# A change to a kernel

A Trainium2 kernel in raw Bass. Each change is traced through the code before it is run; then its result is given, and at the end why.

## The inputs

From the reference program:

~~~python
D_MODEL = 1024
BATCH = 1
SEQ = 256
DEPTH = 2
EPS = 1e-6
M_HEADS = 4
M_DH = D_MODEL // 8
M_W = M_HEADS * M_DH
M_CHUNK = 128
CONV_K = 4
B_HEADS = 8
B_DH = D_MODEL // 16
B_W = B_HEADS * B_DH
MOBA_BLOCK = 256
MOBA_TOPK = 3
MOBA_QCHUNK = 64
C_HEADS = 8
C_DH = D_MODEL // 16
C_VDH = 2 * C_DH
C_W = C_HEADS * C_VDH
C_QBLOCK = 128
PEER_HEADS = 8
PEER_NKEYS = 128
PEER_N = PEER_NKEYS * PEER_NKEYS
PEER_DK = 256
PEER_TOPK = 16
PEER_TOK_CHUNK = 128
IN_EVEN = 4 * M_W + 2 * M_HEADS + 3 * B_W
MIX_EVEN = M_W + B_W
IN_ODD = 4 * C_HEADS * C_DH + C_HEADS * C_VDH
N_EVEN = (DEPTH + 1) // 2
N_ODD = DEPTH // 2
DEPTH_2 = 1
HEAD_DIM = 64
MEM_LEN = 256
GRID_W = 64
NA_HEADS = D_MODEL // (2 * HEAD_DIM)
NA_WIN_ROWS = 8
NA_WIN_COLS = 16
DIL_PAIRS = ((128, 1), (512, 4), (2048, 16))
DIL_GROUPS = len(DIL_PAIRS)
DIL_HEADS_PER_GROUP = D_MODEL // (4 * HEAD_DIM)
DIL_HEADS = DIL_GROUPS * DIL_HEADS_PER_GROUP
DIL_BLOCK = 128
MEM_HEADS = 4
T5_BUCKETS = 32
T5_MAX_DIST = 1024
def setup_inputs(seed=0):
    out = dict(first_inputs(seed))
    for name, value in second_inputs(seed + 1).items():
        if name != "x":
            out[name + "_2"] = value
    return out
def setup_inputs(seed=0):
    import zlib
    import numpy as np
    out = dict(_drawn_inputs(seed))
    spreads = {}
    factors = {'norm_mix_g': 2.987,
     'ev_igate_b': 8.0,
     'ev_mnorm_g': 2.896,
     'ev_qn_g': 3.937,
     'ev_kn_g': 5.23,
     'od_qn_g': 4.071,
     'od_kn_g': 3.066,
     'g_mix_2': 2.908,
     'qk_gain_2': 3.791,
     't5_table_2': 3.173,
     'g_mem_2': 8.0,
     'b_r1_2': 50.44,
     'b_r2_2': 27.112,
     'od_onorm_g': 3.363,
     'na_rpb_2': 5.596,
     'g_ffn_2': 8.0}
    for name, (base, spread) in spreads.items():
        noise = np.random.default_rng([zlib.crc32(name.encode()), seed]).standard_normal(out[name].shape)
        drawn = base * np.exp(spread * noise) if base else spread * noise
        out[name] = jnp.asarray(drawn.astype(out[name].dtype))
    for name, factor in factors.items():
        out[name] = (out[name] * factor).astype(out[name].dtype)
    return out
~~~

## The kernel

This version passes the check below. Parts that the changes do not touch are left out, as marked.

~~~python
import math
from contextlib import ExitStack
import numpy as np
import concourse.bass as bass
from concourse import mybir
F32 = mybir.dt.float32
U32 = mybir.dt.uint32
ALU = mybir.AluOpType
ACT = mybir.ActivationFunctionType
AX = mybir.AxisListType
P = 128
D = 1024
S = 256
T = S // P
KT = D // P
# ... lines 16 to 23 left out
GRID_W, NA_KR, NA_KC = 64, 15, 31
# ... lines 25 to 43 left out
C_ID, C_DIST, C_MASKT, C_NAM, C_BLK, C_IOTA = 0, 128, 512, 768, 832, 960
# ... lines 45 to 49 left out
G_EVQ, G_EVK, G_ODQ, G_ODK, G_NAQ, G_NAK, G_DLQ, G_DLK, G_MMQ, G_MMK = range(10)
# ... lines 51 to 83 left out
def weight_stream():
# ... lines 85 to 95 left out
    def vec(n):
# ... lines 97 to 136 left out
def attention_segments(stage, v):
# ... lines 138 to 144 left out
        for i, (qt, kt, b, bias, val) in enumerate(parts):
            segs.append(dict(u=u, i=i, q=qt[b:b + 64, :], k=kt[b:b + 64, :], bias=bias, v=val, first=i == 0,
                             last=i == len(parts) - 1, keys=(P, S) if bias[0] == "alibi" else (S, S)))
    if stage == "moba":
        for h in range(B_HEADS):
            qt, base = head(8, h)
            kt, _ = head(12, h)
            bias = ("alibi", [dist[:, (1 - t) * P:(1 - t) * P + (t + 1) * P] for t in range(T)], -slope(h))
            unit(4 + h // 2, base, [(qt, kt, base, bias, (v["zn"], 1024 + 64 * h))])
    if stage == "block2":
        for h in range(NA_HEADS):
            qt, base = head(0, h)
            kt, _ = head(4, h)
            bias = ("add", [na_bias[:, h, (2 - 2 * t) * GRID_W:(2 - 2 * t) * GRID_W + S] for t in range(T)])
# ... lines 159 to 172 left out
def program(nc, a, out):
    ctx = ExitStack()
    with ctx:
        ctx.enter_context(nc.allow_non_contiguous_dma(reason="small parameter columns"))
        def sb(name, shape, dt=F32):
            return ctx.enter_context(nc.sbuf_tensor(name, shape, dt))
        def sem(name):
            return ctx.enter_context(nc.semaphore(name))
# ... lines 181 to 190 left out
        work = arena[:, 30720:32768]
# ... lines 192 to 195 left out
        gains = cst[:, C_GAIN:C_GAIN + 10]
# ... lines 197 to 205 left out
        eps = sb("eps", [P, 1])
# ... lines 207 to 212 left out
        ident = cst[:, C_ID:C_ID + P]
# ... lines 214 to 218 left out
        blk = cst[:, C_BLK:C_BLK + P]
# ... lines 220 to 237 left out
        def zt2(c):
            b, c = (zbuf, c) if c < 16 else (mod, c - 16)
            return b[:, c * S:(c + 2) * S]
        zn = zbuf[:, 4096:4096 + T * 1536].rearrange("p (t n) -> p t n", t=T)
        gp = ctx.enter_context(nc.psum_tensor("gp", [P, 2, 512], F32))
        sp_ = ctx.enter_context(nc.psum_tensor("scores", [P, 2, 512], F32))
        tp = ctx.enter_context(nc.psum_tensor("turned", [P, 2, 512], F32))
# ... lines 245 to 254 left out
        gemm_moved = sem("gemm_moved")
# ... lines 256 to 261 left out
        turn_moved = sem("turn_moved")
        qk_sq = sem("qk_sq")
        qk_sum = sem("qk_sum")
        qk_root = sem("qk_root")
        qk_inv = sem("qk_inv")
        qk_spread = sem("qk_spread")
        qk_done = sem("qk_done")
# ... lines 269 to 289 left out
        gates_c = sem("gates_c")
        mm_s = sem("ml_scores")
        mm_b = sem("ml_bcast")
        mm_arg = sem("ml_arg")
        mm_exp = sem("ml_exp")
# ... lines 295 to 300 stand in the diff
        hn_rt = sem("hn_rt")
        keys_in = sem("keys_in")
        scale_ready = sem("scale_ready")
        keys_t = sem("keys_t")
# ... lines 305 to 354 left out
        mem_in = sem("mem_in")
# ... lines 356 to 386 left out
        phase_slots = {}
        for n, (name, _, _) in enumerate(slots):
            phase_slots.setdefault(name, []).append(n)
        vec_slots = phase_slots["vec"]
        turns_of = dict(ada=(2, 0, 3, 1), vec=(2, 3), lead=(0, 1), last=(2, 3, 1, 0))
        place, before, use, taken, held = [], [], [], {}, [0] * RING
# ... lines 393 to 416 left out
        def group_end(n):
            return group_of[n, len(slots[n][2]) - 1] + 1
        def slot_free(engine, n):
            if n in vec_slots:
                engine.wait_ge(acc_done, vec_slots.index(n) + 1)
            else:
                engine.wait_ge(gemm_done, group_end(n))
# ... lines 424 to 436 left out
        att = {s: attention_segments(s, views) for s in ("moba", "block2")}
        seg_base, unit_base, nsegs, nunits = {}, {}, 0, 0
        for s_name in ("moba", "block2"):
# ... lines 440 to 442 left out
        LAG = {"moba": 3, "block2": 5}
# ... lines 444 to 447 left out
        logits = {"moba": [work[:, CH * i:CH * (i + 1)] for i in range(4)],
                  "block2": [work[:, 0:3 * CH], flat_h[:, 0:3 * CH]]}
        turned_p = {"moba": [y[:, t, CH:2 * CH] for t in range(T)],
                    "block2": [work[:, 3 * CH:4 * CH], flat_h[:, 3 * CH:4 * CH]]}
        def logit(stage_name, sg, j, t):
            slots_ = logits[stage_name]
            if stage_name == "moba":
# ... lines 455 to 457 left out
        def unit_logits(stage_name, u, t=None):
            un = units_of(stage_name)[u]
            j = un["first"]
            if stage_name == "moba":
# ... lines 462 to 466 left out
        def score_bank(j):
            return (sp_, gp)[j // 2 % 2][:, j % 2, :]
        def units_of(stage_name):
            return att[stage_name][0]
        def logit_slots(stage_name):
            return 4 if stage_name == "moba" else 6
        QK = {"moba": [(8, G_EVQ), (10, G_EVQ), (12, G_EVK), (14, G_EVK)],
              "block2": [(0, G_NAQ), (2, G_NAQ), (4, G_NAK), (6, G_NAK), (8, G_DLQ), (10, G_DLQ), (12, G_DLQ),
# ... lines 475 to 480 stand in the diff
        for s_name in ("moba", "block2"):
            qk_base[s_name] = n
            qk_bank[s_name] = n // 4
            n += len(QK[s_name])
# ... lines 485 to 511 left out
        mo_sig = tk[:, 1536:2560].rearrange("p (t n) -> p t n", t=T)
# ... lines 513 to 571 left out
        def _(sync):
# ... lines 573 to 601 left out
            for n in range(2):
                held = len(slots) - RING + n
                sync.wait_ge(gemm_done, group_end(held))
# ... lines 605 to 650 left out
        def _(pool):
            own = [0]
            def link(ins):
                own[0] += 1
                ins.then_inc(pool_own, 1)
                pool.wait_ge(pool_own, own[0])
# ... lines 657 to 661 left out
            def divide_rows(stage_name):
                units, segs = att[stage_name]
                u0 = unit_base[stage_name]
                for i, sg in enumerate(segs):
# ... lines 666 to 669 left out
                    if sg["keys"][0] == S:
                        c0 = CH * (i % 6 % 3)
                        rows = logits[stage_name][i % 6 // 3][:, c0:c0 + CH].rearrange("p (t n) -> p t n", t=T)
                        pool.tensor_tensor(rows, rows, inv.unsqueeze(2).to_broadcast([P, T, S]), ALU.mult).then_inc(scale_ready, 1)
# ... lines 674 to 736 left out
        def _(pe):
            def project(name, part=slice(None), tile=None):
                for n in phase_slots[name][part]:
# ... lines 740 to 743 left out
                    for j, grp in enumerate(groups):
# ... lines 745 to 747 left out
                        if g >= 2:
                            pe.wait_ge(gemm_moved, g - 1)
                        bank = gp[:, g % 2, :]
                        if grp[0] == "part":
                            for kk in range(2):
                                for j in range(4):
                                    k = 2 * j + kk
                                    mm = pe.matmul(bank[32 * j:32 * (j + 1), :], cact[:, k:k + 1].to_broadcast([P, 32]), w[:, k, :],
                                                   start=kk == 0, stop=kk == 1, skip_group_check=True)
                        elif grp[0] == "quarters":
                            pe.wait_ge(gemm_moved, g)
                            m = grp[1]
                            pe.matmul(bank, quarter.to_broadcast([P, P]), ada_part[m % 2], start=True, stop=False)
                            mm = pe.matmul(bank, ident[0:24, m:m + 1].to_broadcast([24, P]), ada_b[:, :], start=False, stop=True)
                        elif grp[0] in ("sum", "row"):
                            i = vec_slots.index(n)
                            r = 32 * (grp[2] % 4)
                            pe.wait_ge(acc_done, i + 1)
                            if grp[0] == "sum":
                                mm = pe.matmul(bank, ones1[:, 0:1].to_broadcast([P, P]), weighed_w[i], start=True, stop=True)
                            else:
                                mm = pe.matmul(bank[r:r + 1, :], ones1[:, 0:1], weighed_w[i], start=True, stop=True)
                        elif grp[0] == "rows":
# ... lines 771 to 773 left out
                        elif grp[0] == "tile0":
# ... lines 775 to 778 left out
                        elif grp[0] == "rows2":
# ... lines 780 to 789 left out
            def keep_clock(name, n):
                pe.wait_ge(gemm_moved, last_group[name])
                for _ in range(n):
                    pe.matmul(gp[:, 0, :], ident, cst[:, 0:512], start=True, stop=True)
# ... lines 794 to 797 left out
            def turn_rows(rows, halves=2):
                for b in range(halves):
# ... lines 800 to 802 left out
                    for c in range(4):
                        k = 4 * b + c
                        mm = pe.transpose(tp[:, n % 2, c * P:(c + 1) * P], rows[:, k * P:(k + 1) * P], ident)
# ... lines 806 to 808 left out
                pe.wait_ge(h_ready, T * (n + 1))
                turn(h)
            def hT_ready():
                pe.wait_ge(turn_moved, turned[0])
# ... lines 813 to 819 stand in the diff
                if j == 0:
                    pe.wait_ge(qk_inv, qk_bank[stage_name] + b + 1)
                if i >= 2:
# ... lines 823 to 837 stand in the diff
                         (7, 0, (), (10, 11)), (7, 1, (), ())]
                for m, tile, sums, spreads in steps:
                    project("in2", slice(m, m + 1), tile=tile)
                    for i in sums:
                        head_sum("block2", i)
                    for i in spreads:
                        head_spread("block2", i)
            def attention(stage_name):
# ... lines 846 to 857 left out
                def turn_weights(i):
# ... lines 859 to 862 left out
                    for c in range(T):
                        for t in range(T):
                            if c * P < sg["keys"][t]:
                                mm = pe.transpose(tp[:, i % 2, c * S + t * P:c * S + (t + 1) * P],
                                                  logit(stage_name, sg, i, t)[:, c * P:(c + 1) * P], ident)
# ... lines 868 to 892 left out
            def gate_columns():
# ... lines 894 to 896 left out
                for c, row in enumerate((G_, EM_)):
                    for t in range(T):
                        mm = pe.transpose(tp[:, 0, 4 * (2 * c + t):4 * (2 * c + t) + 4], row[:, t * P:(t + 1) * P], ident[0:4, 0:4])
                mm.then_inc(gates_t, 1)
            def mlstm():
                pe.wait_ge(silu_done, 8)
                pe.wait_ge(gates_c, 1)
                def scores(hh):
# ... lines 905 to 908 left out
                    pe.matmul(tp[:, hh % 2, 0:S], ident[0:4, hh:hh + 1].to_broadcast([4, P]), NM_,
                              start=True, stop=True).then_inc(mm_b, 1)
                    pe.matmul(sp_[:, hh % 2, 0:S], k[:, 0:P], q, start=True, stop=True)
                    pe.matmul(sp_[:, hh % 2, S:S + P], k[:, P:S], q[:, P:S], start=True, stop=True).then_inc(mm_s, 1)
                scores(0)
# ... lines 914 to 919 stand in the diff
                    pt = ml_p[:, hh % 2, :]
                    o = op[:, hh % 2, :]
                    for rhs, c0, w in ((None, 0, P), (ones1, S, 1)):
                        for t in range(T):
                            for u in range(t + 1):
                                r = ones1[:, 0:1] if rhs is not None else zn[:, u, P * hh:P * (hh + 1)]
# ... lines 926 to 931 stand in the diff
                else:
                    pe.wait_ge(loaded, 16 * (NLOADS + 1))
                for c in range(2):
                    mm = pe.transpose(sp_[:, 1, c * P:(c + 1) * P], keys[:, c, :], ident)
# ... lines 936 to 965 left out
            def spread_ada(i):
# ... lines 967 to 970 left out
                pe.matmul(gp[:, i % 2, :], quarter[r:r + 1, :].to_broadcast([1, P]), ada_rows[r:r + 1, m // 4, :],
                          start=True, stop=True).then_inc(ada_spread, 1)
            def spread_columns():
                pe.wait_ge(ada_moved, 6)
                for m in range(4):
                    r = 32 * m
                    bank = (gp, tp)[m // 2][:, m % 2, :]
# ... lines 978 to 1021 left out
            def sum_squares(t, j):
                pe.wait_ge(d_sq, 4 * t + j + 1)
                pe.matmul(sp_[32 * j:32 * (j + 1), 0, :], blk[:, 48:80], soft[j % 2], start=True, stop=True).then_inc(d_sqsum, 1)
# ... lines 1025 to 1102 left out
            def memory_part(j, half):
                q = q_of(T, j)
                w = ring1[j].rearrange("p (k c) -> p k c", k=KT)
                if half == 0:
                    pe.wait_ge(w1_in[j], 16 * (q // 2 + 1))
                    pe.wait_ge(d_moved, q - 1)
                for k in range(KT):
                    if j == 0:
                        mm = pe.matmul(gp[:, j, half * S:(half + 1) * S], w[:, k, half * P:(half + 1) * P], hT[:, k, :],
                                       start=k == 0, stop=k == KT - 1)
                    else:
                        mm = pe.matmul(gp[:, j, half * S:(half + 1) * S], hT[:, k, half * P:(half + 1) * P], w[:, k, :],
                                       start=k == 0, stop=k == KT - 1)
                if half == 1:
                    mm.then_inc(d_mm, 1)
            def memory_rows():
# ... lines 1119 to 1122 left out
                for j in range(2):
                    for half in range(2):
                        rows_to(THIRD + 43 + 4 * j + 2 * half)
                        hT_ready()
                        memory_part(j, half)
# ... lines 1128 to 1133 left out
            keep_clock("ada", 6)
# ... lines 1135 to 1137 left out
            for g in range(DIL_GROUPS):
                mm = pe.matmul((tp if g < 2 else op)[0:DIL_HPG, g % 2, 0:TW], t5_tab[:, g * DIL_HPG:(g + 1) * DIL_HPG], t5_hot,
                               start=True, stop=True)
            mm.then_inc(t5_mm, 1)
            gates()
            for m in range(7):
                project("in0", slice(m, m + 1))
                if m == 1:
# ... lines 1146 to 1154 stand in the diff
            attention("moba")
            hT_ready()
            pe.wait_ge(o_read, 4)
            for t in range(T):
                project("out0", tile=t)
            project("vec", slice(14, 16))
# ... lines 1161 to 1164 left out
            for m in range(RING):
                project("wq0", slice(m, m + 1))
                if m == 0:
                    project("vec", slice(16, 18))
                pe.wait_ge(gemm_moved, group_of[phase_slots["wq0"][m], 0] + 1)
                score_first(m)
            project("vec", slice(18, 20))
# ... lines 1172 to 1177 left out
            keep_clock("wq0", 8)
# ... lines 1179 to 1182 left out
            pe.wait_ge(qk_done, qk_base["block2"] + len(QK["block2"]))
            pe.wait_ge(gemm_moved, last_group["in2"])
# ... lines 1185 to 1195 left out
            def expert(s0, i):
                e2 = s0 // 3
                for j in range(2):
                    pe.wait_ge(p_in[s0 + j], i * 16 + (pieces_in(s0 + j) + 16))
                    w = moe_slot[s0 + j].rearrange("p (k c) -> p k c", k=KT)
                    for b in range(2):
                        if not (isinstance(i, int) and e2 == 0):
                            pe.wait_ge(e_act, i * 4 + (2 * e2 + b - 1))
                        bank = (sp_ if j == 0 else gp)[:, b, :]
# ... lines 1205 to 1225 left out
            pe.matmul(tp[:, 0, N_EXP:2 * N_EXP], earlier, picked[:, 1, :], start=False, stop=True).then_inc(rank_done, 1)
            pe.wait_ge(over_ready, 1)
            pe.matmul(tp[:, 1, 0:1], all_ones, over[:, 0:1], start=True, stop=True).then_inc(over_sum, 1)
# ... lines 1229 to 1274 left out
            def turn_sel(p, before):
                pe.wait_ge(sel_ready, p + 1)
                for t in range(T):
                    if before:
                        pe.wait_ge(scat_read, p * 4 - (1 - t))
                    pe.transpose(tp[:, t, 0:P], selg[:, t, :], ident).then_inc(selt_done, 1)
# ... lines 1281 to 1324 left out
        def _(act):
            own = [0]
            def link(ins):
                own[0] += 1
                ins.then_inc(act_own, 1)
                act.wait_ge(act_own, own[0])
            def move(name, part=slice(None), tile=None):
                for n in phase_slots[name][part]:
                    for i, grp in enumerate(slots[n][2]):
                        if tile is not None and i != tile:
                            continue
                        g = group_of[n, i]
                        act.wait_ge(gemm_done, g + 1)
                        bank = gp[:, g % 2, :]
                        if grp[0] == "part":
                            dst = ada_part[grp[1] % 2]
                        elif grp[0] == "quarters":
                            dst = mod[:, grp[1] * CH:(grp[1] + 1) * CH]
                        elif grp[0] == "sum":
                            _, l, m = grp
                            dst = mod[:, m * CH:(m + 1) * CH] if m < 10 else g2[:, l, (m - 10) * CH:(m - 9) * CH]
                        elif grp[0] == "row":
                            r = 32 * (grp[2] % 4)
                            dst, bank = ada_rows[r:r + 1, grp[2] // 4, :], bank[r:r + 1, :]
                        elif grp[0] == "cols":
                            dst = zt2(grp[2])
                        elif grp[0] == "tile0":
                            dst = zbuf[:, grp[2] * S:(grp[2] + 4) * S].rearrange("p (c n) -> p c n", c=4)[:, :, 0:P]
                            bank = bank.rearrange("p (c n) -> p c n", c=4)
                        else:
                            buf, c0 = grp[2]
                            buf = zn if buf == "zn" else y
                            if grp[0] == "rows":
                                dst = buf[:, grp[1], c0:c0 + CH]
                            else:
                                dst = buf[:, :, c0:c0 + S]
                                bank = bank.rearrange("p (t n) -> p t n", t=T)
                        act.activation(dst, bank, ACT.Copy).then_inc(gemm_moved, 1)
# ... lines 1363 to 1366 left out
            def move_turned_rows(t, halves=2):
                for b in range(halves):
                    n = turned[0]
                    act.wait_ge(turn_done, n + 1)
                    act.activation(hT[:, 4 * b:4 * b + 4, t * P:(t + 1) * P],
                                   tp[:, n % 2, :].rearrange("p (c n) -> p c n", c=4), ACT.Copy).then_inc(turn_moved, 1)
                    turned[0] += 1
            def norm(n):
                act.wait_ge(sumsq, norm_count(n))
                act.activation(small[:, 62:64], small[:, 60:62], ACT.Sqrt).then_inc(rootd, 1)
            def head_square(stage_name, i):
                n0 = qk_base[stage_name]
                if i >= 2:
                    act.wait_ge(qk_sum, n0 + i - 1)
# ... lines 1381 to 1392 stand in the diff
                for m, tile, squares, bank in steps:
                    move("in2", slice(m, m + 1), tile=tile)
                    if squares:
                        act.wait_ge(gemm_moved, group_end(phase_slots["in2"][m]))
                    for i in squares:
                        head_square("block2", i)
                    if bank is not None:
                        head_root("block2", bank)
            def attention(stage_name):
# ... lines 1402 to 1405 left out
                for j in range(len(segs) + lag):
                    i = j - lag
                    if 0 <= i < len(segs):
# ... lines 1409 to 1413 left out
                        if q0:
                            act.activation(pt[:, 0:S], tp[:, i % 2, 0:S], ACT.Copy)
                            act.activation(pt[:, S + P:2 * S], tp[:, i % 2, S + P:2 * S], ACT.Copy).then_inc(t_moved, 1)
                        else:
                            act.activation(pt, tp[:, i % 2, :], ACT.Copy).then_inc(t_moved, 1)
                    if j < len(segs) and segs[j]["last"]:
                        u = segs[j]["u"]
                        act.wait_ge(m_done, u0 + u + 1)
                        for t in range(T):
                            lp = unit_logits(stage_name, u, t)
                            k = 2 * (u % 4) + t
                            ins = act.activation(lp, lp, ACT.Exp, bias=nmax[:, k:k + 1], accum_out=den[:, k:k + 1])
                        ins.then_inc(e_done, 1)
            def gates_in():
                act.wait_ge(gates_mm, 1)
                for part, (dst, c) in enumerate(((I_, 0), (F_, 1))):
                    ins = act.activation(dst, sp_[0:4, part, 0:S], ACT.Identity, bias=gate_b[:, c:c + 1])
                ins.then_inc(gates_f, 1)
            def gates_rest():
                act.wait_ge(gates_e, 1)
                link(act.activation(E_, A_, ACT.Exp, scale=-1.0))
                act.activation(E_, E_, ACT.Ln, bias=ones1[0:4, 0:1]).then_inc(gates_l, 1)
            def gates_out():
                act.wait_ge(gates_e, 2)
                act.activation(EM_, EM_, ACT.Exp, scale=-1.0).then_inc(em_ready, 1)
            def move_gates():
                act.wait_ge(gates_t, 1)
                act.activation(small[:, 0:16], tp[:, 0, 0:16], ACT.Copy).then_inc(gates_c, 1)
            def silu(c):
                act.wait_ge(conv_done, c + 1)
                act.activation(zt(c), work[:, (c % CONVS) * S:(c % CONVS + 1) * S], ACT.Silu).then_inc(silu_done, 1)
            def mlstm():
                act.wait_ge(gates_c, 1)
                for hh in range(M_HEADS):
                    act.wait_ge(mm_arg, hh + 1)
                    arg = ml_arg[:, hh % 2, :]
                    act.activation(arg[:, 0:S], arg[:, 0:S], ACT.Exp, bias=ml_cols[:, 0, 0, hh:hh + 1])
                    act.activation(arg[:, S:S + P], arg[:, S:S + P], ACT.Exp, bias=ml_cols[:, 0, 1, hh:hh + 1]).then_inc(mm_exp, 1)
                act.activation(mo_sig, zn[:, :, 512:1024], ACT.Sigmoid).then_inc(sig_done, 1)
                act.wait_ge(hn_sq, 1)
                act.activation(small[:, 32:40], small[:, 24:32], ACT.Sqrt).then_inc(hn_rt, 1)
# ... lines 1455 to 1470 left out
            def weigh_row(n):
# ... lines 1472 to 1479 left out
                act.activation(diag[:, n % DIAGS, :], ident, ACT.Copy, scale=coef[:, c:c + 1]).then_inc(diag_ready, 1)
# ... lines 1481 to 1486 left out
            def tile_root(n):
                act.wait_ge(d_sumsq, n + 1)
                act.activation(small[:, 21:22], small[:, 20:21], ACT.Sqrt).then_inc(d_root, 1)
            def first_layer_rows():
                for s in range(2, 110):
# ... lines 1492 to 1496 left out
                    if s >= 26 and (s - 26) % 4 == 0 and (s - 26) // 4 < 6:
                        i = (s - 26) // 4
                        act.wait_ge(ada_spread, i + 1)
                        act.activation(mod[:, (4 + i) * CH:(5 + i) * CH], gp[:, i % 2, :], ACT.Copy).then_inc(ada_moved, 1)
# ... lines 1501 to 1511 left out
            def move_turned_tile(t, first, shifted):
                for b in range(2):
                    act.wait_ge(d_turned, first + b + 1)
                    dst = hT[:, 4 * b:4 * b + 4, t * P:(t + 1) * P]
                    if not shifted:
                        act.activation(dst, tp[:, b, :].rearrange("p (c n) -> p c n", c=4), ACT.Copy).then_inc(d_hT, 1)
                        continue
                    act.wait_ge(modc_ready, 1)
                    for c in range(4):
                        k = 4 * b + c
                        ins = act.activation(dst[:, c, :], tp[:, b, c * P:(c + 1) * P], ACT.Identity,
                                             scale=modc[:, KT + k:KT + k + 1], bias=modc[:, k:k + 1])
# ... lines 1524 to 1547 left out
            def second_layer(t):
                base = SLOTS * (t + 1)
                for s in range(2, 110):
# ... lines 1551 to 1561 left out
                    if s == 27:
                        act.wait_ge(d_sqsum, 4 * t + 4)
                        act.activation(root64, sp_[:, 0, :], ACT.Sqrt, scale=1.0 / 64, bias=eps[:, 0:1]).then_inc(d_sqroot, 1)
                    if 40 <= s < 40 + 2 * C_HEADS and s % 2 == 0:
# ... lines 1566 to 1569 left out
                        for c in range(2):
                            k = 2 * (hh % 4) + c
                            part = soft[n % 3][:, c * S:c * S + nk]
                            ins = act.activation(part, part, ACT.Exp, bias=nmax[:, k:k + 1], accum_out=den[:, k:k + 1])
                        ins.then_inc(a_exp, 1)
                    if 42 <= s < 42 + 2 * C_HEADS and s % 2 == 0:
# ... lines 1576 to 1581 left out
                        act.activation(softT[hh % 2][:, 0:w], tp[:, hh % 2, 0:w], ACT.Copy).then_inc(a_moved, 1)
                    if s == 61:
                        act.wait_ge(d_ysq, t + 1)
                        act.activation(small[:, 0:8], small[:, 0:8], ACT.Sqrt).then_inc(d_yroot, 1)
# ... lines 1586 to 1599 left out
            def memory_rows():
# ... lines 1601 to 1607 left out
                act.activation(zt2(22), gp[:, 0, :], ACT.Copy).then_inc(d_moved, 1)
                rows_to(THIRD + 52)
                act.wait_ge(d_mm, q_of(T, 2))
                act.activation(memv, gp[:, 1, :].rearrange("p (t n) -> p t n", t=T), ACT.Copy).then_inc(d_moved, 1)
# ... lines 1612 to 1617 left out
            move("ada")
# ... lines 1619 to 1621 left out
            gates_rest()
            for m in range(7):
                move("in0", slice(m, m + 1))
                if m == 0:
# ... lines 1626 to 1639 stand in the diff
            tile_root(0)
            move("out0", tile=1)
            move("vec", slice(14, 16))
            move_turned_rows(0)
# ... lines 1644 to 1646 left out
            for m in range(RING):
                move("wq0", slice(m, m + 1))
                if m == 0:
                    move("vec", slice(16, 18))
                move_scores(0, 0, 2 * m)
            move("vec", slice(18, 20))
# ... lines 1653 to 1663 left out
            move("out2", tile=0)
            tile_root(4 + 2 * T)
            move("out2", tile=1)
# ... lines 1667 to 1681 left out
            def silu(p):
                act.wait_ge(p_used, p * PIECES + 8)
                act.activation(hid_rows, gp[:, 0, :], ACT.Silu).then_inc(up_silu, 1)
            def move_hidden(p):
                act.wait_ge(hid_turned, p + 1)
                act.activation(hid, gp[:, 0, :].rearrange("p (f n) -> p f n", f=4), ACT.Copy).then_inc(hid_moved, 1)
            def move_sel(p):
                for t in range(T):
                    act.wait_ge(selt_done, p * 2 + (t + 1))
                    act.activation(selT[:, t, :], tp[:, t, 0:P], ACT.Copy).then_inc(selt_moved, 1)
# ... lines 1692 to 1718 left out
        def _(v):
            own = [0]
            def link(ins):
                own[0] += 1
                ins.then_inc(dve, 1)
                v.wait_ge(dve, own[0])
# ... lines 1725 to 1747 left out
            def head_norms(stage_name):
                q = QK[stage_name]
                n0 = qk_base[stage_name]
                b0 = qk_bank[stage_name]
                for i, (c, g) in enumerate(q):
                    if i % 4 == 0:
                        b = i // 4
                        v.wait_ge(qk_root, b0 + b + 1)
                        v.reciprocal(norm_scale(b), norm_scale(b)).then_inc(qk_inv, 1)
                    v.wait_ge(qk_spread, n0 + i + 1)
                    v.scalar_tensor_tensor(out=zt2(c), in0=zt2(c), scalar=gains[:, g:g + 1], in1=tp[:, i % 2, :],
                                           op0=ALU.mult, op1=ALU.mult).then_inc(qk_done, 1)
            def attention(stage_name):
# ... lines 1761 to 1765 left out
                for j in range(len(segs) + lag + 2):
# ... lines 1767 to 1775 left out
                                ins = v.scalar_tensor_tensor(out=dst, in0=sg["bias"][1][t], scalar=sg["bias"][2], in1=sc,
                                                             op0=ALU.mult, op1=ALU.add)
                            elif sg["bias"][0] == "add":
                                ins = v.tensor_tensor(dst, sg["bias"][1][t], sc, ALU.add)
# ... lines 1780 to 1795 left out
                    if 0 <= i < len(segs) and segs[i]["last"]:
# ... lines 1797 to 1799 left out
                        v.reciprocal(d, d).then_inc(d_inv, 1)
# ... lines 1801 to 1806 left out
            def weigh(i):
# ... lines 1808 to 1811 left out
                if 4 <= i < 16 or i >= 18:
                    v.wait_ge(gemm_done, group_end(vec_slots[i - 4]))
                v.wait_ge(w_landed[place[n]], 16 * (use[n] + 1))
                link(v.tensor_scalar(acc, w[:, 0, :], cact[:, 0:1], None, ALU.mult))
                link(v.scalar_tensor_tensor(out=acc[0:24, :], in0=ada_b[:, :], scalar=ident[0:24, 12 * l + m:12 * l + m + 1],
# ... lines 1817 to 1822 left out
            def weigh_and_gate():
                def convolve(c):
                    acc = work[:, (c % CONVS) * S:(c % CONVS + 1) * S]
# ... lines 1826 to 1849 left out
                v.wait_ge(gemm_moved, group_end(phase_slots["in0"][0]))
# ... lines 1851 to 1854 left out
                v.wait_ge(gemm_moved, group_end(phase_slots["in0"][1]))
# ... lines 1856 to 1859 left out
            def mlstm():
                v.wait_ge(gates_c, 1)
                v.wait_ge(bias_w, 48)
                v.wait_ge(gemm_done, group_end(vec_slots[13]))
                def log_weights(hh):
                    arg = ml_arg[:, hh % 2, :]
                    v.wait_ge(mm_b, hh + 1)
# ... lines 1867 to 1872 stand in the diff
                    if hh + 1 < M_HEADS:
                        log_weights(hh + 1)
                    v.wait_ge(mm_exp, hh + 1)
                    v.wait_ge(mm_s, hh + 1)
# ... lines 1877 to 1883 left out
                    link(v.tensor_scalar(small[:, 52:54], o[:, S:S + 2], -1.0, None, ALU.mult))
                    link(v.tensor_tensor(d, small[:, 52:54], o[:, S:S + 2], ALU.max))
                    link(v.tensor_tensor(d, d, ml_cols[:, 1, :, hh], ALU.max))
                    link(v.reciprocal(d, d))
                    for t in range(T):
# ... lines 1889 to 1894 stand in the diff
                r = small[:, 32:40].rearrange("p (t h) -> p t h", t=T)
                v.wait_ge(sig_done, 1)
                v.wait_ge(mem_in, 16)
# ... lines 1898 to 1904 stand in the diff
                    link(v.tensor_reduce(small[:, c0 + t * nh:c0 + (t + 1) * nh], sq[:, t], AX.X, ALU.add))
                v.tensor_scalar(small[:, c0:c0 + T * nh], small[:, c0:c0 + T * nh], 1.0 / dh, EPS, ALU.mult, ALU.add).then_inc(hn_sq, 1)
                v.wait_ge(hn_rt, n)
                link(v.reciprocal(small[:, c1:c1 + T * nh], small[:, c1:c1 + T * nh]))
            def first_residual(t):
                v.wait_ge(gemm_moved, group_of[phase_slots["out0"][-1], t] + 1)
# ... lines 1911 to 1913 left out
            def first_norm(t):
                v.wait_ge(d_root, t + 1)
                v.wait_ge(gvec_in, 16 * 2)
                link(v.reciprocal(small[:, 22:23], small[:, 21:22]))
# ... lines 1918 to 1923 left out
            def pick_round(rows, best, where, r):
                part = slice(8 * r, 8 * r + 8)
# ... lines 1926 to 1935 left out
            def topk(l, t, u, stage):
# ... lines 1937 to 1946 left out
                if stage == 2:
                    v.tensor_copy(topf, topi)
                    link(v.tensor_tensor(cand.rearrange("p (i j) -> p i j", i=TOPK),
                                         top[:, 0, :].unsqueeze(2).to_broadcast([P, TOPK, TOPK]),
                                         top[:, 1, :].unsqueeze(1).to_broadcast([P, TOPK, TOPK]), ALU.add))
# ... lines 1952 to 2051 left out
            def second_layer(t):
                base = SLOTS * (t + 1)
                for s in range(2, 109):
# ... lines 2055 to 2062 left out
                    if s == 28:
                        v.wait_ge(d_sqroot, t + 1)
                        v.reciprocal(root64, root64).then_inc(d_sqinv, 1)
# ... lines 2066 to 2084 left out
                    if s == 62:
# ... lines 2086 to 2088 left out
                        v.tensor_tensor(yh, yh, onorm.unsqueeze(1).to_broadcast([P, C_HEADS, P]), ALU.mult).then_inc(d_y, 1)
# ... lines 2090 to 2106 left out
            def last_norm(t):
                v.wait_ge(d_root, 4 + 2 * T + t + 1)
                v.wait_ge(gvec_in, 16 * 6)
                link(v.reciprocal(small[:, 22:23], small[:, 21:22]))
# ... lines 2111 to 2114 left out
            def mix2_norm(t):
                v.wait_ge(d_root, 2 + 2 * T + t + 1)
                v.wait_ge(gvec_in, 16 * 5)
                link(v.reciprocal(small[:, 22:23], small[:, 21:22]))
# ... lines 2119 to 2122 left out
            def memory_rows():
# ... lines 2124 to 2135 left out
                link(v.reciprocal(small[:, 58:60], small[:, 62:64]))
# ... lines 2137 to 2147 left out
            v.memset(eps[:], EPS)
            v.wait_ge(loaded, 16 * NLOADS)
            link(v.memset(ones1[:], 1.0))
            for g in (G_EVQ, G_ODQ, G_NAQ, G_DLQ, G_MMQ):
                link(v.tensor_scalar(gains[:, g:g + 1], gains[:, g:g + 1], 0.125, None, ALU.mult))
            v.wait_ge(gemm_moved, last_group["ada"])
# ... lines 2154 to 2156 left out
            for g in range(DIL_GROUPS):
                ins = v.tensor_tensor(t5_mask[:, g * TW:(g + 1) * TW], t5_mask[:, g * TW:(g + 1) * TW],
                                      (tp if g < 2 else op)[0:DIL_HPG, g % 2, 0:TW], ALU.add)
                link(ins)
            v.sem_inc(t5_sum, 1)
# ... lines 2162 to 2168 stand in the diff
                weigh(i)
            first_residual(0)
            sum_of_squares(0)
            v.wait_ge(lam_in, 32)
# ... lines 2173 to 2188 left out
            v.wait_ge(gemm_done, group_end(vec_slots[VECS - 1]))
# ... lines 2190 to 2198 left out
            for hh in range(NA_HEADS):
                nb = na_bias[:, hh, :].rearrange("p (j n) -> p j n", j=6)
                ins = v.tensor_tensor(nb, nb, na_mask.unsqueeze(1).to_broadcast([P, 6, GRID_W]), ALU.add)
            link(ins)
            head_norms("block2")
            attention("block2")
            v.sem_inc(y_ready, 1)
            for t in range(T):
                v.wait_ge(gemm_moved, group_of[phase_slots["out2"][-1], t] + 1)
# ... lines 2208 to 2297 left out
            def take_up(p):
                v.wait_ge(up_silu, p + 1)
                v.tensor_tensor(hid_rows, hid_rows, gp[:, 1, :], ALU.mult).then_inc(up_act, 1)
            def add_pair(p):
                for n in range(4):
# ... lines 2303 to 2305 left out
                    v.tensor_tensor(acc, acc, (op if apart else tp)[:, n % 2, :], ALU.add).then_inc(scat_read, 1)
# ... lines 2307 to 2313 left out
            v.tensor_copy(flag, tp[:, 1, 0:1]).then_inc(flag_ready, 1)
# ... lines 2315 to 2324 left out
            def expert(e2, i):
                for b in range(2):
# ... lines 2327 to 2330 left out
                    v.tensor_tensor(aT[:, 2 * b:2 * b + 2, :], uT[:, 2 * b:2 * b + 2, :],
                                    gp[:, b, :].rearrange("p (c n) -> p c n", c=2), ALU.mult).then_inc(e_act, 1)
# ... lines 2333 to 2400 left out
~~~

## The check

Each version is built for the chip and then run in the instruction-level simulator with its race detector on. The run must end, and the outputs must be finite and agree with the reference within bounds. A version can fail by a data race, a semaphore race, a deadlock, NaN or inf, wrong values, a read of memory that it has not written, or a refusal by the build. The simulator fills memory that was never written with NaN and refuses most reads of bytes that still belong to an earlier tile.

## Change 1, to the kernel above

~~~diff
--- before.py
+++ after.py
@@ -295,6 +295,7 @@
         mm_p = sem("ml_p")
         mm_o = sem("ml_o")
         mm_read = sem("ml_read")
+        ml_y = sem("ml_y")
         em_ready = sem("em_ready")
         sig_done = sem("sig_done")
         hn_sq = sem("hn_sq")
@@ -475,6 +476,10 @@
                          (14, G_DLK), (16, G_DLK), (18, G_DLK), (20, G_MMQ), (22, G_MMK)]}
         def norm_bank(b):
             return (sp_[:, 0, :], sp_[:, 1, :], op[:, 0, :])[b]
+        def sum_bank(stage_name, b):
+            return op[:, 1, :] if stage_name == "moba" else norm_bank(b)
+        def spread_bank(stage_name, i):
+            return (gp if stage_name == "moba" else tp)[:, i % 2, :]
         def norm_scale(b):
             return (work[:, 1024:1536], work[:, 1536:2048], work[:, 0:512])[b]
         qk_base, qk_bank, n = {}, {}, 0
@@ -813,7 +818,7 @@
             def head_sum(stage_name, i):
                 b, j = divmod(i, 4)
                 pe.wait_ge(qk_sq, qk_base[stage_name] + i + 1)
-                pe.matmul(norm_bank(b)[32 * j:32 * (j + 1), :], blk[:, 48:80], work[:, (i % 2) * 512:(i % 2) * 512 + 512],
+                pe.matmul(sum_bank(stage_name, b)[32 * j:32 * (j + 1), :], blk[:, 48:80], work[:, (i % 2) * 512:(i % 2) * 512 + 512],
                           start=True, stop=True).then_inc(qk_sum, 1)
             def head_spread(stage_name, i):
                 b, j = divmod(i, 4)
@@ -823,15 +828,9 @@
                     pe.wait_ge(qk_done, qk_base[stage_name] + i - 1)
                 for half in range(2):
                     r = 32 * j + 16 * half
-                    mm = pe.matmul(tp[64 * half:64 * (half + 1), i % 2, :], ident[:, r:r + 1].to_broadcast([P, 64]),
+                    mm = pe.matmul(spread_bank(stage_name, i)[64 * half:64 * (half + 1), :], ident[:, r:r + 1].to_broadcast([P, 64]),
                                    norm_scale(b), start=True, stop=True)
                 mm.then_inc(qk_spread, 1)
-            def head_sums(stage_name):
-                for i in range(len(QK[stage_name])):
-                    head_sum(stage_name, i)
-                keep_clock("in0", 3)
-                for i in range(len(QK[stage_name])):
-                    head_spread(stage_name, i)
             def project_and_norm():
                 steps = [(0, None, (), ()), (1, None, (0, 1), ()), (2, None, (2, 3), ()), (3, None, (4, 5), (0, 1)),
                          (4, None, (6, 7), (2, 3)), (5, None, (8, 9), (4, 5)), (6, 0, (10, 11), (6, 7)), (6, 1, (), (8, 9)),
@@ -914,6 +913,9 @@
                 for hh in range(M_HEADS):
                     if hh + 1 < M_HEADS:
                         scores(hh + 1)
+                    if hh == 0:
+                        pe.wait_ge(gemm_moved, group_end(vec_slots[13]))
+                        pe.wait_ge(qk_root, 1)
                     pe.wait_ge(mm_p, hh + 1)
                     if hh >= 2:
                         pe.wait_ge(mm_read, hh - 1)
@@ -926,6 +928,7 @@
                                 mm = pe.matmul(o[:, c0 + t * w:c0 + (t + 1) * w], pt[:, (t + u) * P:(t + u + 1) * P], r,
                                                start=u == 0, stop=u == t)
                     mm.then_inc(mm_o, 1)
+                    head_spread("moba", hh)
             def turn_keys(l):
                 if l == 0:
                     pe.wait_ge(keys_in, 16)
@@ -1146,9 +1149,11 @@
                     gate_columns()
                 if m:
                     project("vec", slice(2 * m - 2, 2 * m))
+            for i in range(len(QK["moba"])):
+                head_sum("moba", i)
             project("vec", slice(12, 14))
             mlstm()
-            head_sums("moba")
+            pe.wait_ge(ml_y, T)
             pe.wait_ge(qk_done, len(QK["moba"]))
             turn(y, 1)
             pe.wait_ge(gemm_moved, group_end(vec_slots[13]))
@@ -1381,12 +1386,7 @@
                 act.activation(work[:, (i % 2) * 512:(i % 2) * 512 + 512], zt2(QK[stage_name][i][0]), ACT.Square).then_inc(qk_sq, 1)
             def head_root(stage_name, b):
                 act.wait_ge(qk_sum, qk_base[stage_name] + 4 * b + 4)
-                act.activation(norm_scale(b), norm_bank(b), ACT.Sqrt, scale=1.0 / 64, bias=eps[:, 0:1]).then_inc(qk_root, 1)
-            def head_norms(stage_name):
-                for i in range(len(QK[stage_name])):
-                    head_square(stage_name, i)
-                    if i % 4 == 3:
-                        head_root(stage_name, i // 4)
+                act.activation(norm_scale(b), sum_bank(stage_name, b), ACT.Sqrt, scale=1.0 / 64, bias=eps[:, 0:1]).then_inc(qk_root, 1)
             def move_and_norm():
                 steps = [(0, None, (0, 1), None), (1, None, (2, 3), None), (2, None, (4, 5), 0), (3, None, (6, 7), None),
                          (4, None, (8, 9), 1), (5, None, (10, 11), None), (6, 0, (), 2), (6, 1, (), None), (7, None, (), None)]
@@ -1626,14 +1626,19 @@
                     gates_out()
                 if m == 1:
                     move_gates()
-                if m:
+                if m == 6:
+                    act.wait_ge(gemm_moved, group_end(phase_slots["in0"][6]))
+                    for i in range(len(QK["moba"])):
+                        head_square("moba", i)
+                    head_root("moba", 0)
+                    move("vec", slice(10, 12))
+                elif m:
                     move("vec", slice(2 * m - 2, 2 * m))
                 if m in (1, 2):
                     for c in range(4 * m - 4, 4 * m):
                         silu(c)
             move("vec", slice(12, 14))
             mlstm()
-            head_norms("moba")
             move_turned(1)
             attention("moba")
             move("out0", tile=0)
@@ -1867,6 +1872,8 @@
                     v.tensor_tensor(arg[:, 0:S], maskT, tp[:, hh % 2, 0:S], ALU.add)
                     v.tensor_tensor(arg[:, S:S + P], maskT[:, 0:P], tp[:, hh % 2, P:S], ALU.add).then_inc(mm_arg, 1)
                 log_weights(0)
+                v.wait_ge(qk_root, 1)
+                v.reciprocal(norm_scale(0), norm_scale(0)).then_inc(qk_inv, 1)
                 for hh in range(M_HEADS):
                     arg = ml_arg[:, hh % 2, :]
                     pt = ml_p[:, hh % 2, :]
@@ -1889,6 +1896,10 @@
                         ins = v.tensor_scalar(y[:, t, P * hh:P * (hh + 1)], o[:, t * P:(t + 1) * P], d[:, t:t + 1], None, ALU.mult)
                         link(ins)
                     v.sem_inc(mm_read, 1)
+                    c, g = QK["moba"][hh]
+                    v.wait_ge(qk_spread, hh + 1)
+                    v.scalar_tensor_tensor(out=zt2(c), in0=zt2(c), scalar=gains[:, g:g + 1], in1=spread_bank("moba", hh),
+                                           op0=ALU.mult, op1=ALU.mult).then_inc(qk_done, 1)
                 yh = y[:, :, 0:512].rearrange("p t (h n) -> p t h n", h=M_HEADS)
                 sq = h[:, :, 0:512].rearrange("p t (h n) -> p t h n", h=M_HEADS)
                 rms_heads(yh, sq, 24, 32, M_HEADS, M_DH, 1)
@@ -1898,7 +1909,7 @@
                 for t in range(T):
                     link(v.tensor_tensor(yh[:, t], yh[:, t], r[:, t, :].unsqueeze(2).to_broadcast([P, M_HEADS, M_DH]), ALU.mult))
                     link(v.tensor_tensor(y[:, t, 0:512], y[:, t, 0:512], mnorm, ALU.mult))
-                    link(v.tensor_tensor(y[:, t, 0:512], y[:, t, 0:512], mo_sig[:, t, :], ALU.mult))
+                    v.tensor_tensor(y[:, t, 0:512], y[:, t, 0:512], mo_sig[:, t, :], ALU.mult).then_inc(ml_y, 1)
             def rms_heads(yh, sq, c0, c1, nh, dh, n):
                 for t in range(T):
                     link(v.tensor_tensor(sq[:, t], yh[:, t], yh[:, t], ALU.mult))
@@ -2162,7 +2173,6 @@
             weigh_and_gate()
             v.wait_ge(gemm_moved, last_group["in0"])
             mlstm()
-            head_norms("moba")
             attention("moba")
             v.sem_inc(y_ready, 1)
             for i in range(14, 16):
~~~

### Trace

1. The hunks in order:
 - New semaphore `ml_y`.
 - `sum_bank`: moba sums go to `op[:, 1, :]`; block2 keeps `norm_bank(b)`.
 - `spread_bank`: moba uses gp bank i%2; block2 keeps tp.
 - PE `head_sum` and `head_spread` use these helpers; `head_sums` goes, with its `keep_clock("in0", 3)`.
 - PE `mlstm` gains two waits at hh == 0 and `head_spread("moba", hh)` at the end of each trip.
 - The PE main line issues four `head_sum` before vec 12:14, and waits `ml_y >= T` before `turn(y, 1)`.
 - ACT `head_root` reads `sum_bank`; its `head_norms` goes. Squares and root now run at m == 6, before vec 10:12 is moved.
 - DVE `mlstm` takes the reciprocal of `norm_scale(0)` and four `scalar_tensor_tensor` on `zt2(c)`. The last multiply increments `ml_y` instead of linking.
 - The DVE call `head_norms("moba")` goes.

2. Can ACT and PE block each other at m == 6? Call the last in0 group g0. ACT has moved g0, then waits `gemm_moved >= group_end(in0[6])`, which is g0+1, its own count. It issues squares 0 and 1; square 2 waits `qk_sum >= 1`. PE reaches `head_sum(0)` only after `project("vec", slice(10, 12))`. With one group per vec slot, as `weighed_w[i]` suggests, these are g0+1 and g0+2, and `pe.wait_ge(gemm_moved, g - 1)` asks for g0 and g0+1. Both are met without ACT moving a vec group. PE then does sum 0 (qk_sq 1) and sum 1 (qk_sq 2); squares 2 and 3 follow sums 0 and 1, then sums 2 and 3, and the root waits `qk_sum >= 4`. Vec 12 (g0+3) needs g0+2, moved by ACT after the root. The cycle does not form.

3. Does vec 10 or 11 depend on DVE work that waits for the new steps? `acc_done` comes from `weigh`, whose printed waits are `gemm_done` of vec i-4 (6 and 7 for these), earlier on PE, and `w_landed` for the slot's load. The new `v.wait_ge(qk_root, 1)` is inside `mlstm`, after `weigh_and_gate()` and a wait on vec 13's gemm. No cycle comes from there.

4. Work columns 0:1024 (squares) and 1024:1536 (root): are they still convolution buffers at m == 6? `silu(c)` runs for c = 0..3 at m = 1 and 4..7 at m = 2, each after `conv_done`. PE's `silu_done, 8` shows eight in all. ACT's `gemm_moved` wait at m == 6 is for the increment of a copy that ACT issues after all these `silu` reads, and every convolution write precedes a `conv_done` already awaited by ACT. Those bytes are released. The definitions of `ml_arg` and `ml_p` are left out; the root's result now stays live through `mlstm`, so an overlap with work 1024:1536 cannot be excluded by a printed line. The `gemm_done` wait on vec 13 at the head of DVE `mlstm` suggests reuse of the weighed-weight region rather than work, but that is only an inference.

5. Squares read `zt2(8)`, 10, 12, 14, which ACT itself moved. The Trainium skill on DVE says that an engine's queue order alone does not make a read after write safe; the explicit `gemm_moved` wait covers even the last in0 slot. The later DVE overwrite follows square → sum → root → `qk_root`. That hazard is ordered.

6. op bank 1: the sums write all four 32-partition strips, so the root reads 128 initialised rows. The earlier t5 use is `op[..., g % 2]` with g = 2, bank 0. The mlstm output at hh = 0 uses bank 0, while hh = 1 uses bank 1; PE has already waited `qk_root >= 1` at hh == 0. The Trainium skill's PSUM page describes a collision per bank and quadrant; ACT's read is finished before PE writes bank 1 again.

7. gp banks: could a spread overwrite an unread vec result? PE waits `gemm_moved, group_end(vec_slots[13])` before the first spread, so ACT has moved both banks. That wait also covers the older `last_group["in0"]` wait lost with `keep_clock`. Spread 0 uses bank 0, spread 1 bank 1; spread 2 waits `qk_done >= 1`, spread 3 `qk_done >= 2`. The DVE reads of banks 0 and 1 are thereby complete.

8. The interleaving by hand. DVE: log_weights(0), `qk_root`, reciprocal giving qk_inv = 1. PE hh = 0: scores(1), mm_p 1, outputs giving mm_o 1, then spread 0 after `qk_inv >= 1`, giving qk_spread 1. DVE hh = 0 has already issued log_weights(1), served by scores(1). It consumes mm_o 1, signals mm_read 1, waits qk_spread 1, gives qk_done 1. DVE hh = 1 wants mm_b 3 from scores(2), which PE issues after spread 0. PE hh = 2 waits mm_read 1 and, in the spread, qk_done 1. At hh = 3: mm_read 2, qk_done 2. DVE ends with qk_done 4. The first waits in `scores` are left out, but the printed additions on PE require only earlier trips, and DVE's `qk_spread` wait requires the spread that PE issues in the same trip, right after the outputs giving mm_o. Trips advance.

9. The new DVE operands: `in0` in SBUF, `in1` in PSUM, a `[P, 1]` gain. That is one PSUM tensor input, permitted for this engine. c = 8, 10, 12, 14 and the gain indices come from `QK["moba"]` in the same order as the removed loop; the values are the same.

10. `ml_y` replaces the link. The multiply reads y after a linked multiply. The next t touches another y row block, so there is no missing intra-DVE dependency. Two increments give ml_y = 2 = T. `turn(y, 1)` with one half reads columns 0:512; moba attention's printed turned buffers use CH:2*CH. PE has the right completion signal, replacing the ordering formerly implied by `qk_done`.

11. Does attention start too early? PE waits ml_y and qk_done 4. The latter follows DVE's hh = 3 reads of op and gp, and the last tp reads precede it. DVE logits over work 1024:1536 follow `qk_spread >= 4`, so PE has finished reading the scale. Score banks sp_ and gp are drained.

12. Block2 selects `norm_bank` and tp as before. `qk_bank["block2"]` = 1 still matches one moba root and reciprocal. Printed callers of the deleted helpers are removed too.

13. No printed line leads to a failure. The riskiest new access is the spread into gp while vec moves drain it, closed by `pe.wait_ge(gemm_moved, group_end(vec_slots[13]))`. Residual doubt is the unprinted placement of `ml_arg` and `ml_p` against the longer-lived scale in work. The forecast is a pass.

Verdict before the run: it passes the check (chance of passing: 80 in 100).

### Result

The version passed the check.

## Why change 1 passed

A near version failed with a data race:

~~~text
RaceCondition: Single-core race (core 0)
WRITE(y) without proper synchronization with prior op READ(y) which is PE instruction #324, but this WRITE is only synchronized with PE instructions through #323.
Prior Instruction I-3115 :  PE Matmult wait:S[turn_moved]>=3 out=[dt.float32@turned_set:[[1024, 128], [1, 128]]] in=[dt.float32@cst_set:[[1501, 128], [1, 128]], dt.float32@y_set:[[2048, 128], [1, 128]]] start_tensor_calc=True stop_tensor_calc=True is_transpose=True tile_size=(128, 128) tile_position=(0, 0) 
[cut]
~~~

From that version to this one:

~~~diff
--- before.py
+++ after.py
@@ -296,4 +296,5 @@
         mm_o = sem("ml_o")
         mm_read = sem("ml_read")
+        ml_y = sem("ml_y")
         em_ready = sem("em_ready")
         sig_done = sem("sig_done")
@@ -1153,4 +1154,5 @@
             project("vec", slice(12, 14))
             mlstm()
+            pe.wait_ge(ml_y, T)
             pe.wait_ge(qk_done, len(QK["moba"]))
             turn(y, 1)
@@ -1908,5 +1910,5 @@
                     link(v.tensor_tensor(yh[:, t], yh[:, t], r[:, t, :].unsqueeze(2).to_broadcast([P, M_HEADS, M_DH]), ALU.mult))
                     link(v.tensor_tensor(y[:, t, 0:512], y[:, t, 0:512], mnorm, ALU.mult))
-                    link(v.tensor_tensor(y[:, t, 0:512], y[:, t, 0:512], mo_sig[:, t, :], ALU.mult))
+                    v.tensor_tensor(y[:, t, 0:512], y[:, t, 0:512], mo_sig[:, t, :], ALU.mult).then_inc(ml_y, 1)
             def rms_heads(yh, sq, c0, c1, nh, dh, n):
                 for t in range(T):
~~~

The place most easily broken is `turn(y, 1)`. Before the change, PE waited for `qk_done` 4, and DVE raised it in `head_norms("moba")`, called after `mlstm()`. That count therefore also said that DVE had finished scaling y.

The change moves the four `qk_done` increments into the `hh` loop. The fourth now arrives before `rms_heads` and before the multiplies by r, `mnorm` and `mo_sig`, which still write `y[:, t, 0:512]`. `pe.wait_ge(qk_done, len(QK["moba"]))` alone no longer covers them.

`pe.wait_ge(ml_y, T)` does. Each t's last multiply increments `ml_y`, so 2 means that both tiles hold their final values.

The near version lacks exactly these lines. Its message names a PE transpose that reads y, I-3115, and a WRITE(y) ordered only with PE through #323, not with #324. The writer is not named; it is likely one of the DVE multiplies after the loop.

The deciding rule comes from the code and the message: a semaphore covers only work ahead of its increment. The Trainium skill's overview gives the ground for it: the engines run in parallel and synchronise only through semaphores.

The trace in hindsight. The forecast was right. Step 10 decided it: `ml_y` reaches 2 = T and replaces "the ordering formerly implied by `qk_done`", which is just what the near version lost. Step 13 instead called the spread into gp the riskiest access; step 7's `gemm_moved` wait does close that one.



Step 2 took one group per vec slot from a hint, step 4 left the placement of `ml_arg` and `ml_p` open, and step 8 leaned on unprinted waits in `scores`. The pass, with the race detector on, shows that none of the three does harm in the simulator, though it does not print the lines that are left out; no chip was run.

To carry over. When increments of a semaphore are moved earlier on an engine, list every wait on it and check what later writes of that engine, here the scaling of y, the old position also covered.
